# A change to a kernel

A Trainium2 kernel in Tile. Each change is traced through the code before it is run; then its result is given, and at the end why.

## The inputs

From the reference program:

~~~python
D_MODEL = 1024
BATCH = 1
SEQ = 256
DEPTH = 2
GRID_W = 64
CTX_LEN = 256
N_MIXERS = 2
HEAD_DIM = 64
DA_HEADS = D_MODEL // (2 * HEAD_DIM)
NA_HEADS = D_MODEL // HEAD_DIM
NA_WIN_ROWS = 8
NA_WIN_COLS = 16
D_FF = ((8 * D_MODEL + 3 * 256 - 1) // (3 * 256)) * 256
ROPE_THETA = 10000.0
Q_BLOCK = 128
EPS = 1e-6
DEPTH_2 = 1
D_CONV = D_MODEL
CONV_WIDTH = 3
MLA_HEADS = 8
QK_NOPE = 128
QK_ROPE = 64
V_HEAD = 128
Q_LORA = 256
KV_LORA = 128
MEM_LEN = 256
MEM_HEADS = 4
MEM_HEAD_DIM = D_MODEL // MEM_HEADS
N_EXPERTS = 16
EXPERT_FF = 1024
CAPACITY_FACTOR = 2
IN_COLS = 3 * D_CONV + Q_LORA + KV_LORA + QK_ROPE + 2 * D_MODEL
_drawn_inputs = setup_inputs
def setup_inputs(seed=0):
    out = dict(first_inputs(seed))
    for name, value in second_inputs(seed + 1).items():
        if name != "x":
            out[name + "_2"] = value
    return out
def setup_inputs(seed=0):
    import zlib
    import numpy as np
    out = dict(_drawn_inputs(seed))
    spreads = {}
    factors = {'norm_mix': 2.88,
     'da_lambda_q1': 4.303,
     'da_lambda_k1': 8.0,
     'da_subln': 3.575,
     'na_rpb': 8.0,
     'norm_mix_g_2': 2.962,
     'conv_b_2': 5.307,
     'q_norm_g_2': 8.0,
     'kv_norm_g_2': 8.0,
     'b_gate_2': 5.979,
     'norm_mem_g_2': 8.0,
     'norm_memkv_g_2': 8.0,
     'norm_moe_g_2': 3.894,
     'norm_final_g_2': 2.828}
    for name, (base, spread) in spreads.items():
        noise = np.random.default_rng([zlib.crc32(name.encode()), seed]).standard_normal(out[name].shape)
        drawn = base * np.exp(spread * noise) if base else spread * noise
        out[name] = __import__('jax').numpy.asarray(drawn.astype(out[name].dtype))
    for name, factor in factors.items():
        out[name] = (out[name] * factor).astype(out[name].dtype)
    return out
~~~

## The kernel

This version passes the check below. Parts that the changes do not touch are left out, as marked.

~~~python
from contextlib import ExitStack
import numpy as np
import concourse.bass as bass
import concourse.tile as tile
from concourse import mybir
F32 = mybir.dt.float32
BF16 = mybir.dt.bfloat16
F32R = mybir.dt.float32r
AF = mybir.ActivationFunctionType
ALU = mybir.AluOpType
AX = mybir.AxisListType
PSUM = bass.MemoryType.PSUM
DRAM = bass.MemoryType.DRAM
P = 128
D = 1024
KD = 8
FF = 2816
NB = FF // P
EPS = 1e-6
LAM_INIT = 0.8 - 0.6 * float(np.exp(-0.3 * 0))
# ... lines 21 to 27 stand in the diff
         ("da_subln", 1), ("norm_final_g_2", 8)]
_VOFF = {}
_n = 0
for _name, _r in _VECS:
    _VOFF[_name] = _n
    _n += _r
NVEC = _n
def _consts():
    f = np.float32
    ident = np.eye(P, dtype=f)
# ... lines 38 to 53 left out
    ones = np.ones((P, P), f)
# ... lines 55 to 59 left out
    slots = np.tile(np.arange(1, CAP + 1, dtype=f)[None, :], (P, 1))
    parts = [("ident", ident), ("ones", ones), ("tri", tri), ("slots", slots),
# ... lines 62 to 66 left out
    return np.ascontiguousarray(np.concatenate([a for _, a in parts], axis=1)), off
_CONST, _COFF = _consts()
_CCUT = (0, _COFF["cos"][0], _COFF["c2"][0], _CONST.shape[1])
def _bcast_rows(ap, n):
    return bass.AP(tensor=ap.tensor, offset=ap.offset, ap=[[0, P], [1, n]])
# ... lines 72 to 80 stand in the diff
        self.src, self.r0, self.nk, self.c0, self.ncol, self.uses, self.late = src, r0, nk, c0, ncol, uses, late
        self.view, self.item, self.ready = None, 0, 0.0
class _Item:
    def __init__(self, fn, raw=None, views=()):
        self.fn, self.raw, self.views, self.got, self.low, self.done = fn, raw, list(views), [], [], False
class _H:
    pass
def _body(tc, I, out, dbg=None):
    nc = tc.nc
    ctx = ExitStack()
    cnt = [0]
    def T(pool, shape, dt=F32, tag=None, bufs=None):
        cnt[0] += 1
        kw = {} if bufs is None else {"bufs": bufs}
        SZ[(pool.name, tag)] = (max(SZ.get((pool.name, tag), (0, 0))[0], int(np.prod(shape[1:])) * 4), bufs or pool.bufs)
        return pool.tile(shape, dt, tag=tag, name=f"{tag}_{cnt[0]}", **kw)
    def pool(stack, name, bufs=1, **kw):
        return stack.enter_context(tc.tile_pool(name=name, bufs=bufs, reuse_waits="tile", **kw))
    with ctx:
        ctx.enter_context(tc.manual_schedule())
        dram = ctx.enter_context(tc.tile_pool(name="dram", bufs=1, space=DRAM))
        cp = pool(ctx, "cp")
        small = pool(ctx, "small", 8)
        pss = ExitStack()
        ps_s = pool(pss, "ps_s", 2, space=PSUM)
        ps_po = pool(pss, "ps_po", 1, space=PSUM)
        PS = {"mm": pool(pss, "ps_mm", 3, space=PSUM), "t": pool(pss, "ps_t", 2, space=PSUM)}
# ... lines 108 to 113 left out
        h_l = T(cp, [P, KD, 256], tag="h_l")
        nc.gpsimd.memset(negh, -0.5)
        def C(name):
            a, b = _COFF[name]
            g = sum(a >= c for c in _CCUT[1:])
            return cst[g][:, a - _CCUT[g]:b - _CCUT[g]]
# ... lines 120 to 123 left out
        def copy_alt(dst, src):
            alt[0] += 1
            if alt[0] % 2:
                nc.scalar.activation(dst, src, AF.Copy)
            else:
                nc.vector.tensor_copy(dst, src)
        def tp_tile():
            return T(PS["t"], [P, 512], tag="tp")
        def mm_tile():
            return T(PS["mm"], [P, 512], tag="mm")
        def s_tile():
            return T(ps_s, [P, 512], tag="s")
# ... lines 136 to 140 left out
        W = {}
        clock = [0.0]
        later = []
        side = {"queue": [], "active": [], "done": 0, "since": 0, "acc": 0.0, "quantum": 1.0, "stagger": 3}
        def defer(us, fn):
            later.append((clock[0] + us, fn))
        def run_later(force=False):
            while True:
                due = [x for x in later if force or x[0] <= clock[0]]
# ... lines 150 to 199 left out
        state = {"load": 0, "live": 0, "busy": 0, "item": 0, "dma": 0.0, "late": 0, "hold": False, "strict": True, "used": 0}
        raws, lates = [], []
        extra_loads, spare = [], []
        drip = [0, 0]
        def add(fn, raw=None, views=()):
            it = _Item(fn, raw, views)
            if raw is not None:
                lst = lates if raw.late else raws
                if not lst or lst[-1] is not raw:
                    raw.item = len(items)
                    lst.append(raw)
            items.append(it)
            if drip[0] and raw is not None and not raw.late:
                drip[1] += 1
                if drip[1] % drip[0] == 0:
                    pour(1)
# ... lines 216 to 250 left out
        def split_next(it):
            rv = it.views[len(it.got)](it.raw.view)
# ... lines 253 to 259 left out
            def low():
                if low in it.low:
                    it.low.remove(low)
                    nc.vector.tensor_sub(lv, rv, hv.bitcast(F32))
                    it.raw.uses -= 1
                    if it.raw.uses == 0:
                        state["live"] -= 1
# ... lines 267 to 293 left out
        def mm3(ps, lhs, rhs, first, last):
            lh, ll = lhs
            rh, rl = rhs
            nc.tensor.matmul(ps, lh, rh, start=first, stop=False)
            nc.tensor.matmul(ps, lh, rl, start=False, stop=False)
            nc.tensor.matmul(ps, ll, rh, start=False, stop=last)
            spend(0.65 if ps.shape[1] > 256 else 0.33)
        class Op:
# ... lines 302 to 305 left out
            def pop(self):
                key, fn = self.steps.pop(0)
                self.todo.remove(key)
                fn()
            def need(self, k=None, s=None):
                while (self.nk if k is None else k + 1) > len(self.hi) and not self.todo:
                    clock[0] += 0.2
                    run_later()
                for i in sorted(self.owed):
                    if k is None or i <= k:
                        self.owed[i]()
                while self.todo if k is None else (s, k) in self.todo:
                    if self.steps:
                        self.pop()
# ... lines 320 to 322 left out
            def pace(self, us, step):
                def one():
                    if self.steps:
                        self.pop()
                        if self.steps:
                            defer(step, one)
                defer(us, one)
            def at(self, k, t0, n):
                return self.hi[k][:, t0:t0 + n], self.lo[k][:, t0:t0 + n]
        def add_B(src, r0, nk, c0, ncols, X, t0, nt, sink, first=False):
            def run(hls, m0, first=False):
                pss_ = [mm_tile() for _ in hls]
                segs = [(t, 256) for t in range(0, nt, 256)] if first else [(0, nt)]
                if not first:
                    X.need()
                for t, n in segs:
# ... lines 339 to 344 stand in the diff
                for j, ps in enumerate(pss_):
                    sink(m0 + j, ps[:, :nt])
            for cc in range(0, ncols, 256):
                raw = _Raw(src, r0, nk, c0 + cc, 256, 2)
                vs = [lambda v, j=j: v[:, :, j * P:(j + 1) * P] for j in range(2)]
                if first and cc == 0:
# ... lines 351 to 354 left out
        def add_A(src, r0, nk, c0, ncols, X, toks, sink):
            def run(hls, cc):
                X.need()
                for t in toks:
                    ps = mm_tile()
# ... lines 360 to 363 left out
            for cc in range(0, ncols, 256):
                vs = [lambda v, k0=k0: v[:, k0:min(k0 + 4, nk), :] for k0 in range(0, nk, 4)]
                add(lambda hls, cc=cc: run(hls, cc), _Raw(src, r0, nk, c0 + cc, 256, len(vs)), vs)
        def add_R(src, r0, nk, X, R, final, first=False):
            def run_first(hls, m0):
                n = 256 * len(R.streams)
                pss_ = [mm_tile() for _ in hls]
# ... lines 371 to 374 left out
                for j, ps in enumerate(pss_):
                    for s in range(len(R.streams)):
                        R.sink(m0 + j, s, ps[:, s * 256:s * 256 + 256], final)
            def run(hls, m0, segs, per, last):
                X.need()
                if last:
                    state["hold"] = True
                for gi, (t0, n) in enumerate(segs):
                    for j in range(len(hls) * per):
                        hv, lv = hls[j // per]
                        ps = tp_tile() if last and (j + gi) % 2 == 0 else mm_tile()
# ... lines 386 to 393 left out
            nt = 256 * len(R.streams)
# ... lines 395 to 407 left out
        def power(ms):
            r = T(small, list(ms.shape), tag=f"rstd{ms.shape[1]}", bufs=4)
            nc.gpsimd.tensor_tensor(r, ms, negh[:, :ms.shape[1]], ALU.pow)
            return r
        def mean_eps(ss, width, eps=EPS):
            ms = T(small, list(ss.shape), tag=f"ms{ss.shape[1]}", bufs=4)
            nc.vector.tensor_scalar(ms, ss, 1.0 / width, eps, ALU.mult, ALU.add)
            return ms
        def columns(pc, c, sqs, first=True, last=True):
            for i in range(2):
                for n, sq in enumerate(sqs):
                    nc.tensor.matmul(pc[:, c + i:c + i + 1], sq[:, i * P:(i + 1) * P], C("ones")[:, 0:1],
                                     start=(n == 0), stop=(n == len(sqs) - 1))
        def diagonals(r):
            dgs = []
            for i in range(2):
                dg = T(W["wk"], [P, P], tag="dg", bufs=2)
                nc.vector.tensor_scalar(dg, C("ident"), r[:, i:i + 1], None, ALU.mult)
# ... lines 426 to 429 left out
                nc.tensor.matmul(ps[:, i * P:(i + 1) * P], C("ones"), dg, start=True, stop=True)
# ... lines 431 to 456 left out
        def later_low(X, k, fn, us):
            def low():
                if X.owed.pop(k, None):
                    fn()
# ... lines 461 to 468 left out
        def direct(h, A, X, dst=None):
            def fn(k):
# ... lines 471 to 475 left out
                def low():
                    nc.vector.scalar_tensor_tensor(ol, h(k), A(k), oh.bitcast(F32), ALU.mult, ALU.subtract)
                    X.todo.remove((0, k))
# ... lines 479 to 490 left out
        class Residual:
# ... lines 492 to 514 left out
            def squares(self, m, s):
                hb = self.streams[s][:, m, :]
                for v in range(2 if self.scale2 else 1):
# ... lines 518 to 521 left out
                    else:
                        sq = T(W["wk"], [P, 256], tag="sq", bufs=4)
# ... lines 524 to 528 left out
            def finish(self, s):
# ... lines 530 to 559 left out
        MX = Op()
# ... lines 561 to 575 left out
                    nc.tensor.transpose(ps[:, t * P:(t + 1) * P], mem[:, t, k * P:(k + 1) * P], C("ident"))
# ... lines 577 to 596 left out
        def ada_steps(l, r):
            A = _H()
            def step(raw, k):
                if k == 0:
                    A.bt = T(wk, [P, 512], tag="adab")
                    nc.gpsimd.memset(A.bt, 0.0)
                    ab = I["ada_b"]
                    for j in range(4):
                        nc.gpsimd.dma_start(A.bt[32 * j:32 * j + 2, :], bass.AP(
                            tensor=ab.tensor, offset=ab.offset + l * 6144 + r * 2048 + j * 512,
                            ap=[[0, 2], [1, 512]]))
                    A.ps = mm_tile()
                for j in range(4):
                    nc.tensor.matmul(A.ps[32 * j:32 * j + 32, :], scT[:, k, :], raw[:, 0, j * 512:(j + 1) * 512],
                                     start=(k == 0), stop=(k == KD - 1))
                spend(0.9)
                if k == KD - 1:
                    A.row = A.bt
                    nc.vector.tensor_add(A.row, A.ps, A.bt)
                    defer(1.0, fin)
            def fin():
                pt = tp_tile()
                for s in range(4):
                    nc.tensor.transpose(pt[:, s * P:(s + 1) * P], A.row[:, s * P:(s + 1) * P], C("ident"))
                nc.vector.tensor_copy(
                    modT[:, l, r * 16:(r + 1) * 16, :].rearrange("p (j s) t -> p s j t", s=4),
                    pt.rearrange("p (s j t) -> p s j t", s=4, j=4)[:, :, :, 0:2])
            return [(lambda raw, k=k: step(raw, k), _Raw(I["ada_w"][l], k * P, 1, r * 2048, 2048, 1, True))
                    for k in range(KD)]
        bg = []
# ... lines 627 to 653 left out
        def start_x(s):
# ... lines 655 to 660 left out
            for i in range(2):
                dg = T(hidm, [P, P], tag="dg0", bufs=4)
                nc.vector.tensor_scalar(dg, C("ident"), r[:, i:i + 1], None, ALU.mult)
# ... lines 664 to 680 left out
        extra_loads.extend([lambda s=s: load_x(s) for s in (None, 0, 1)])
        add(start_mem)
        mk = [lambda c=c: add_B(wmkv, 0, KD, c, 256, MX, 0, 256, lambda m, ps: sink_mk(m + c // P, ps), first=True)
# ... lines 684 to 713 left out
        R = None
        for l in range(2):
# ... lines 716 to 754 left out
            def diff_unit(A, g, hh, qb):
                q_t, k_t, v_t = A.kv[g]
                at = A.at
                k0 = 0 if qb < 2 else 256
# ... lines 759 to 786 left out
                    nc.tensor.transpose(pt[:, kt * P:(kt + 1) * P], pp[:, kt * P:(kt + 1) * P], C("ident"))
# ... lines 788 to 791 left out
                po = T(ps_po, [P, 512], tag="po")
# ... lines 793 to 798 left out
                ss = T(small, [P, 1], tag="oss")
# ... lines 800 to 809 left out
                nc.tensor.transpose(pt2[:, :P], on, C("ident"))
                yield 1
                nc.scalar.activation(A.oT[:, 2 * g + hh, qb * P:(qb + 1) * P], pt2[:, :P], AF.Copy, scale=sub8)
            def neighbour_unit(A, g, pr, qb, share):
# ... lines 814 to 817 left out
                nm = T(small, [P, 2], tag="nm")
                sm = T(small, [P, 2], tag="sm")
                j0 = 2 - 2 * qb
                S = [s_tile() for _ in range(2)]
# ... lines 822 to 831 left out
                for a in range(2):
                    nc.scalar.activation(e[:, a, :], S[a], AF.Exp, bias=nm[:, a:a + 1], accum_out=sm[:, a:a + 1])
                yield 1
                r = T(small, [P, 2], tag="r")
                nc.vector.reciprocal(r, sm)
                for a in range(2):
                    nc.vector.tensor_scalar(e[:, a, :], e[:, a, :], r[:, a:a + 1], None, ALU.mult)
                yield 1
                for a in range(2):
                    pt = tp_tile()
                    for kt in range(4):
                        nc.tensor.transpose(pt[:, kt * P:(kt + 1) * P], e[:, a, kt * P:(kt + 1) * P], C("ident"))
                    yield 1
                    copy_alt(share.pT[:, a, :, qb * P:(qb + 1) * P], pt.rearrange("p (k q) -> p k q", k=4))
# ... lines 846 to 848 left out
                po = T(ps_po, [P, 512], tag="po")
                for kt in range(4):
                    for a in range(2):
                        c0 = (2 * pr + a) * 64
                        nc.tensor.matmul(po[64 * a:64 * a + 64, :256], v_t[:, kt, c0:c0 + 64],
                                         share.pT[:, a, kt, :], start=(kt == 0), stop=(kt == 3))
                yield 1
                copy_alt(A.oT[:, 2 * g + pr, :], po[:, :256])
            add(start_attn)
            if l == 1:
                bg += ada_steps(1, 2)
                drip[0] = DRIP[1]
# ... lines 861 to 867 stand in the diff
                def start_group(g=g, A=A, NL=NL, l=l, base=base, per=per):
                    if g >= 2:
                        drain(base + per * (g - 1))
                    if l == 0:
                        A.kv[g] = (T(A.at, [P, 2, NL], tag="q"), T(A.at, [P, 2, 512], tag="k"),
# ... lines 873 to 877 left out
                def load_bias(g=g, A=A):
# ... lines 879 to 886 left out
                    nc.gpsimd.tensor_add(bv, bv, C("mask")[:, None, :].to_broadcast([P, 24, 64]))
                add(start_group)
                if l == 0:
                    add_B(wq, 0, KD, g * 256, 256, X, 0, 512,
                          lambda m, ps, g=g, A=A: rope(A, A.kv[g][0], m, ps, 0.125), first=(g == 0))
                    add_B(wq, 0, KD, D + g * 256, 256, X, 0, 512,
                          lambda m, ps, g=g, A=A: rope(A, A.kv[g][1], m, ps, 1.0))
                else:
                    add_B(wq, 0, KD, D + g * 256, 256, X, 0, 512,
                          lambda m, ps, g=g, A=A: copy_alt(A.kv[g][1][:, m, :], ps), first=(g == 0))
                    add(load_bias)
                    add_B(wq, 0, KD, g * 256, 256, X, 0, 256,
                          lambda m, ps, g=g, A=A: nc.scalar.activation(A.kv[g][0][:, m, :], ps, AF.Copy, scale=0.125))
                add_A(wq, 0, KD, 2 * D + g * 256, 256, X, range(4),
                      lambda c, t, ps, g=g, A=A: copy_alt(A.kv[g][2][:, t, :], ps))
                def queue_units(g=g, A=A, l=l):
                    run_later(True)
                    side["quantum"], side["stagger"] = PACE[l]
                    if l == 0:
                        for hh in range(2):
                            for qb in range(4):
                                side["queue"].append(diff_unit(A, g, hh, qb))
                    else:
                        for pr in range(2):
                            sh = _H()
# ... lines 912 to 917 stand in the diff
            for k0, k1 in ((0, 6), (6, 8)):
                O = Op()
                def start_o(k0=k0, k1=k1, O=O, A=A, NL=NL, l=l, base=base, per=per):
                    if k0 == 0:
                        drain(base + per * 3)
                    else:
                        drain()
                    for k in range(k0, k1):
# ... lines 926 to 928 left out
                add_R(wo, k0 * P, k1 - k0, O, R, k1 == KD, k0 == 0)
            add(lambda A=A: A.ap.close())
            Fh = _H()
            X = Op(nst, width=NL)
            R.next = next_stage(l, 4, "norm_ffn", 24, X)
            def start_ffn(l=l, Fh=Fh):
                Fh.s = ExitStack()
                Fh.p = pool(Fh.s, f"hid{l}")
                if l == 0:
# ... lines 938 to 942 left out
                    defer(20, lambda: nc.gpsimd.memset(rep, 0.0))
                    for hh in range(16):
                        defer(24 + 3 * hh, lambda hh=hh: line(hh))
                    defer(80, lambda: nc.gpsimd.tensor_copy(rep[:, 1:8, :],
                                                            rep[:, 0:1, :].to_broadcast([112, 7, 128])))
                    for a in range(8):
                        defer(85 + 3 * a, lambda a=a: nc.gpsimd.dma_start(rpb_d[:, a * 8:(a + 1) * 8, :], rep))
            if l == 1:
                add(flush)
            add(start_ffn)
            wgu = I["ffn_w_gate_up"][l]
            wdn = I["ffn_w_down"][l]
# ... lines 955 to 961 stand in the diff
                Hd = Op(n=nf)
                def start_part(Hd=Hd, Fh=Fh, NL=NL, nf=nf):
                    hh_ = T(Fh.p, [P, KD, NL], F32R, tag="hhi")
                    hl_ = T(Fh.p, [P, KD, NL], F32R, tag="hlo")
                    Hd.t = hh_, hl_
                    Hd.sg = {}
# ... lines 968 to 970 left out
                for fp in range(0, nf, 2):
                    def sink_g(m, ps, fp=fp, Hd=Hd, Fh=Fh, NL=NL):
                        g = Hd.sg[fp + m] = T(Fh.p, [P, NL], tag="sg", bufs=3)
                        nc.scalar.activation(g, ps, AF.Silu)
                    def sink_u(m, ps, fp=fp, Hd=Hd):
                        f = fp + m
                        g = Hd.sg[f]
                        nc.vector.tensor_mul(g, g, ps)
                        def high():
                            nc.scalar.activation(hh_[:, f, :], g, AF.Copy)
                            Hd.hi.append(hh_[:, f, :])
                            Hd.lo.append(hl_[:, f, :])
                            later_low(Hd, f, lambda: nc.vector.tensor_sub(Hd.lo[f], g, Hd.hi[f].bitcast(F32)), 0.8)
                        hh_, hl_ = Hd.t
                        defer(0.5, high)
                    add_B(wgu, 0, KD, (f0 + fp) * P, 256, X, 0, NL, sink_g, first=(f0 == 0 and fp == 0))
                    add_B(wgu, 0, KD, FF + (f0 + fp) * P, 256, X, 0, NL, sink_u)
                add_R(wdn, f0 * P, nf, Hd, R, f0 + nf == NB, True)
            add(lambda Fh=Fh, l=l: (Fh.s.close() if l == 0 else None, dbg and dbg(nc, f"h{l}", h_l)))
        assert not bg
        drip[0] = 0
        win = I["w_in_2"][0]
        B2 = _H()
        X = Op(1)
        gg = T(small, [P, KD], tag="gg", bufs=1)
        def start_second():
            nc.vector.tensor_mul(gg, vec("norm_mix_g_2", 0, 8), vec("norm_final", 0, 8))
            B2.xs = ExitStack()
            xw = pool(B2.xs, "xw", 1, side="right")
# ... lines 1000 to 1002 left out
            R.ready = direct(lambda k: h_l[:, k, :], lambda k: gg[:, k:k + 1], X,
                             lambda k: (xt[:, k, 0], xt[:, k, 1]))
            B2.rest = None
# ... lines 1006 to 1026 left out
        R.next = next_second
        B2.start = start_second
# ... lines 1029 to 1053 left out
        MM, ew = _H(), {}
# ... lines 1055 to 1057 left out
        def sink_cq(m, ps, X_=CQ):
# ... lines 1059 to 1064 left out
            sq = sqs[name, k] = T(B2.cvp, [P, 256], tag="cvy")
# ... lines 1066 to 1078 left out
        def sink_ck(m, ps):
# ... lines 1080 to 1083 left out
            def fin():
                while B2.rest:
                    B2.rest.pop(0)()
                for name, n, dst in (("q_norm_g_2", 2, B2.rq), ("kv_norm_g_2", 1, B2.rk)):
                    ps = s_tile()
                    columns(ps, 256, [sqs[name, k] for k in range(n)])
                    ms = T(small, [P, 2], tag="msq", bufs=2)
# ... lines 1091 to 1114 left out
        raw = _Raw(win, 0, KD, 3 * D + 256, 192, 2)
# ... lines 1116 to 1172 left out
        raw = _Raw(I["w_ukv_2"][0], 0, 1, 0, 2048, 2)
        for hf in range(2):
            add(lambda hls, hf=hf: ukv_part(hls, hf), raw, [lambda v, hf=hf: v[:, :, hf * 1024:(hf + 1) * 1024]])
        def head_unit(pl, scores, scale, outs):
# ... lines 1177 to 1186 left out
            for a in range(2):
                nc.scalar.activation(e[:, a, :], S[:, a, :], AF.Exp, bias=nm[:, a:a + 1], scale=scale,
                                     accum_out=sm[:, a:a + 1])
# ... lines 1190 to 1204 left out
            for o in outs:
                po = T(ps_po, [P, 512], tag="po")
# ... lines 1207 to 1230 left out
        for mp in range(0, KD, 2):
# ... lines 1232 to 1235 left out
            def s_gc(m, ps, tl=tl, mp=mp):
# ... lines 1237 to 1242 left out
                f = mp + m
                def taps():
                    nc.scalar.activation(y, pr[:, 0:256], AF.Identity, scale=vec("conv_w_2", f),
                                         bias=vec("conv_b_2", f))
                    for w in (1, 2):
                        nc.vector.scalar_tensor_tensor(y, pr[:, w:w + 256], vec("conv_w_2", w * 8 + f), y,
                                                       ALU.mult, ALU.add)
                    nc.gpsimd.tensor_mul(y, y, B2.rB)
                defer(1.4, taps)
                tl["y", m] = y
            def s_gb(m, ps, tl=tl):
                y = tl["y", m]
                nc.vector.tensor_mul(y, y, ps)
                defer(0.5, lambda: split_x(y, 256, Z))
            add_B(win, 0, KD, mp * P, 256, X, 0, 256, s_xc)
            add_B(win, 0, KD, 2 * D + mp * P, 256, X, 0, 256, s_gc)
            add_B(win, 0, KD, D + mp * P, 256, X, 0, 256, s_gb)
        gates(3520, 0, "m1")
        add(lambda: B2.xs.close())
        add_B(I["w_conv_out_2"][0], 0, KD, 0, D, Z, 0, 256,
              lambda m, ps: nc.vector.tensor_mul(B2.m1[:, m, :], B2.m1[:, m, :], ps))
        def s_mla(m, ps):
# ... lines 1265 to 1267 left out
            defer(0.8, lambda: split_x(t, 256, Y))
        add(drain)
        add_B(I["w_mla_out_2"][0], 0, KD, 0, D, OM, 0, 256, s_mla)
        def start_mix():
            ew["x"] = pool(ctx, "ewX", 2, side="right")
            MM.x = [T(ew["x"], [P, KD, 256], F32R, tag="ew") for _ in range(2)]
# ... lines 1274 to 1277 left out
        R2.ready = direct(lambda k: h_l[:, k, :], lambda k: vec("norm_mem_g_2", k), XM,
                          lambda k: (MM.x[0][:, k, :], MM.x[1][:, k, :]))
        MM.rB = None
        def next_mem(s, ps, ss):
            def then():
                r = T(W["wk"], [P, 256], tag="rBm", bufs=1)
                nc.scalar.activation(r, ps[:, :256], AF.Copy, scale=1.0 / 16)
# ... lines 1285 to 1294 stand in the diff
                return
            name, e, q = order[ne[0]]
            n = ne[0]
# ... lines 1298 to 1316 stand in the diff
            nc.gpsimd.dma_start(MM.vm, vmem_d)
            MM.wr = T(W["wk"], [P, KD, 3, NE], tag="wr", bufs=1)
            nc.gpsimd.memset(MM.wr, 0.0)
            nc.gpsimd.dma_start(MM.wr[:, :, 1, :], I["w_router_2"][0].rearrange("(k p) e -> p k e", p=P))
            MM.qm = {}
            ew["e"] = pool(ctx, "ewE", N_EARLY, side="right")
            state["dma"] = max(state["dma"], clock[0]) + 6.3
            defer(SPARE[0], lambda: spare.extend([load_e] * N_EARLY))
        def sink_mq(hd, m, ps):
            if m == 0:
                MM.qm[hd] = T(MM.p, [P, 2, 256], tag="qm", bufs=2)
            while MM.rB is None:
                clock[0] += 0.3
                run_later()
            nc.vector.tensor_mul(MM.qm[hd][:, m, :], ps, MM.rB)
        add(start_mem_attn)
        for hd in range(4):
            add_B(I["w_mem_q_2"][0], 0, KD, hd * 256, 256, XM, 0, 256,
                  lambda m, ps, hd=hd: sink_mq(hd, m, ps),
                  first=(hd == 0))
            def queue_mem(hd=hd):
                if hd == 0:
                    OM.hi, OM.lo = [], []
                side["quantum"], side["stagger"] = PACE[3]
                def scores(S):
                    for qb in range(2):
                        for k in range(2):
                            nc.tensor.matmul(S[:, qb, :], MM.qm[hd][:, k, qb * P:(qb + 1) * P],
                                             MM.km[:, 2 * hd + k, :], start=(k == 0), stop=(k == 1))
# ... lines 1346 to 1356 stand in the diff
                    nc.tensor.matmul(MM.pl[:, :2 * NE], h_l[:, m, t * P:(t + 1) * P],
                                     MM.wr[:, m, 1 - t:3 - t].rearrange("p a e -> p (a e)"),
                                     start=(m == 0 and t == 0), stop=(m == KD - 1 and t == 1))
# ... lines 1360 to 1375 stand in the diff
                OM.need()
                O.hi, O.lo = OM.hi[k0:k1], OM.lo[k0:k1]
            add(start_mo)
            add_R(I["w_mem_out_2"][0], k0 * P, k1 - k0, O, R3, fin, k0 == 0)
        add(flush)
        run_items()
        if dbg:
            dbg(nc, "x3", h_l)
        while spare:
            spare.pop(0)()
# ... lines 1386 to 1405 stand in the diff
        mx = T(m0, [P, 2], tag="mx")
        nc.vector.tensor_reduce(mx, pl, AX.X, ALU.max, negate=True)
        nc.vector.tensor_mul(mx, mx, r)
        aff = T(m0, [P, 2, NE], tag="aff")
        sx = T(m0, [P, 2], tag="sx")
# ... lines 1411 to 1439 stand in the diff
        for t in range(2):
            nc.tensor.transpose(pm[:, t * NE:(t + 1) * NE], selT[:, t * P:(t + 1) * P], C("ident")[:NE, :NE])
        sel = T(m0, [P, 2, NE], tag="sel")
        nc.vector.tensor_copy(sel, pm[:, :2 * NE].rearrange("p (t e) -> p t e", t=2))
        pc = mm_tile()
# ... lines 1445 to 1451 stand in the diff
        HE = NE // 2
        def slots(h):
            for t in range(2):
# ... lines 1455 to 1463 stand in the diff
                    for src in (xnh, xnl):
                        nc.tensor.matmul(ps[:, :256], src[:, t, k * P:(k + 1) * P],
                                         S1[:, t, h * HE:(h + 1) * HE].rearrange("p e c -> p (e c)"),
                                         start=(i == 0), stop=(i == 3))
                        i += 1
                if k % 2:
                    nc.scalar.activation(xg[h][:, k, :], ps[:, :256], AF.Copy, scale=vec("norm_moe_g_2", k))
# ... lines 1471 to 1533 stand in the diff
                    nc.tensor.matmul(py[32 * g:32 * g + 32, :256],
# ... lines 1535 to 1572 stand in the diff
    lam = np.concatenate([np.asarray(inputs[n], np.float32).reshape(1, 64) for n in (
        "da_lambda_q1", "da_lambda_k1", "da_lambda_q2", "da_lambda_k2")], axis=1)
    return np.ascontiguousarray(np.concatenate([np.concatenate(rows, axis=0).T,
                                                np.broadcast_to(lam, (P, 256))], axis=1))
_INS = ['x', 'c', 'ctx', 'c_ctx', 'ada_w', 'ada_b', 'norm_mix', 'norm_ffn', 'da_wqkv', 'da_lambda_q1',
# ... lines 1578 to 1581 left out
        'w_mem_out_2', 'norm_moe_g_2', 'w_router_2', 'w_exp_gate_2', 'w_exp_up_2', 'w_exp_down_2',
        'norm_final_g_2']
def kernel(**inputs):
# ... lines 1585 to 1594 left out
    out = nc.dram_tensor("out_0_dram", (1, 256, D), F32, kind="ExternalOutput").ap()
# ... lines 1596 to 1599 left out
~~~

## The check

Each version is built for the chip and then run in the instruction-level simulator with its race detector on. The run must end, and the outputs must be finite and agree with the reference within bounds. A version can fail by a data race, a semaphore race, a deadlock, NaN or inf, wrong values, a read of memory that it has not written, or a refusal by the build. The simulator fills memory that was never written with NaN and refuses most reads of bytes that still belong to an earlier tile. Tile gives a tile its slot at its first write; tiles of one tag take their slots in the order in which the code first writes them, while other ready work may be reordered; a deadlock over slots is found when the kernel is built. The race detector takes semaphore waits and drains, with what follows from them, as order. Queue order serves between TensorE's matmuls and transposes, except in the row-tile case below; on another engine it does not order a compute instruction's write after an earlier compute instruction's read, whatever the distance. It also counts as data races, when nothing orders them, two engines on one PSUM bank and 32-partition quadrant, reads included; two matmuls from different row tiles of one tiling mode into one bank and quadrant; and two Pool instructions in which different Q7 cores both read or both write the same 16 partitions, the cores being counted from each operand's start partition. A wait on an engine's compute instruction covers its earlier compute instructions. Most reads of SBUF or PSUM bytes last written under another tensor's name are refused, padding included.

## Change 1, to the kernel above

~~~diff
--- before.py
+++ after.py
@@ -21,7 +21,7 @@
 NE = 16
 CAP = 32
 N_RAW, N_ADA, N_SPLIT = 3, 2, 4
-N_EARLY, N_LATE = 7, (2, 4)
+N_EARLY, N_LATE = 8, (1, 4)
 _VECS = [("norm_mix", 16), ("norm_ffn", 16), ("norm_final", 8), ("norm_mix_g_2", 8),
          ("conv_w_2", 24), ("conv_b_2", 8), ("q_norm_g_2", 2), ("kv_norm_g_2", 1),
          ("b_gate_2", 16), ("norm_mem_g_2", 8), ("norm_memkv_g_2", 8), ("norm_moe_g_2", 8),
@@ -72,9 +72,10 @@
 DBG = [0]
 SZ = {}
 HOLD = 1.6
+HK = 5
 SPARE = [4.0, 6.0]
 FIN = 6.0
-DRIP = [6, 4]
+DRIP = [3, 4]
 PACE = [(1.25, 3), (1.4, 3), (1.2, 4), (0.7, 5)]
 class _Raw:
     def __init__(self, src, r0, nk, c0, ncol, uses, late=False):
@@ -339,6 +340,8 @@
                     for k in range(nk):
                         if first:
                             X.need(k, (t0 + t) // 256)
+                            if t + n == nt and k == HK:
+                                state["hold"] = False
                         for ps, (hv, lv) in zip(pss_, hls):
                             mm3(ps[:, t:t + n], (hv[:, k, :], lv[:, k, :]), X.at(k, t0 + t, n), k == 0, k == nk - 1)
                 state["hold"] = False
@@ -861,7 +864,7 @@
             if l == 0:
                 add(flush)
                 drip[0] = 1
-                bg += ada_steps(0, 1) + ada_steps(0, 2) + ada_steps(1, 0)
+                bg += ada_steps(0, 1)
             base = n_units[0]
             per = 8 if l == 0 else 4
             for g in range(4):
@@ -912,6 +915,8 @@
                             for qb in range(2):
                                 side["queue"].append(neighbour_unit(A, g, pr, qb, sh))
                 add(queue_units)
+                if l == 0 and g == 1:
+                    bg += ada_steps(0, 2)
             n_units[0] += 4 * per
             R = Residual(streams[:nst], lambda m, s, l=l: modT[:, l, 16 + m, s:s + 1])
             wo = I["da_wo"][0] if l == 0 else I["na_wo"][0]
@@ -955,7 +960,7 @@
             R = Residual(streams[:nst], lambda m, s, l=l: modT[:, l, 40 + m, s:s + 1],
                          (lambda m: vec("norm_final", m)) if l else None)
             if l == 0:
-                bg += ada_steps(1, 1)
+                bg += ada_steps(1, 0) + ada_steps(1, 1)
                 drip[0] = DRIP[0]
             for f0 in range(0, NB, 8):
                 nf = min(8, NB - f0)
@@ -1285,10 +1290,12 @@
                 MM.rB = r
             scale_chain(ps, ss[0], D, then)
         R2.next = next_mem
-        early = []
-        rest = ["x"] * 2 + ["p"] * 3 + ["b"] * N_LATE[1] + ["a"] * N_LATE[0] + ["h"]
+        early = {}
+        rest = ["x"] + ["m"] * N_LATE[1] + ["p"] * 3 + ["a"] * N_LATE[0] + ["h"]
         first = ["e"] * N_EARLY + rest
-        cycle = ["e"] * 4 + ["l"] + ["e"] * (N_EARLY - 4) + rest
+        cycle = ["e"] * 4 + ["x"] + ["e"] * (N_EARLY - 4) + rest
+        first += ["g", "k"] + cycle
+        cycle += ["l", "l"]
         ne = [0]
         def load_e():
             if ne[0] == len(order):
@@ -1298,19 +1305,21 @@
             ne[0] += 1
             k = first[n] if n < len(first) else cycle[(n - len(first)) % len(cycle)]
             down = name == "w_exp_down_2"
-            raw = T(ew[k], [P, KD, 256] if down else [P, 2, D], tag={"l": "ewl", "h": "h_l"}.get(k, "ew"))
+            raw = T(ew[k], [P, KD, 256] if down else [P, 2, D], tag={"l": "ewl", "h": "h_l", "g": "xg1"}.get(k, "ew"), bufs=2 if k == "l" else None)
             state["dma"] += 2.9
             src = I[name][0, e]
             src = src[:, q * 256:(q + 1) * 256] if down else src[q * 256:(q + 1) * 256, :]
-            nc.sync.dma_start(raw, src.rearrange("(k p) c -> p k c", p=P))
-            early.append(raw)
+            (nc.gpsimd if n < N_EARLY else nc.sync).dma_start(raw, src.rearrange("(k p) c -> p k c", p=P))
+            early[name, e, q] = raw
         order = [(n, e, q) for e in range(NE) for n in ("w_exp_gate_2", "w_exp_up_2", "w_exp_down_2")
                  for q in range(4)]
+        order.insert(first.index("k"), order.pop(3))
         def start_mem_attn():
             if dbg:
                 dbg(nc, "x2", h_l)
             B2.ss.close()
-            mp_ = MM.p = pool(B2.s, "mp")
+            MM.s = ExitStack()
+            mp_ = MM.p = pool(MM.s, "mp")
             MM.km = T(mp_, [P, 8, 256], tag="km")
             MM.vm = T(mp_, [P, 2, D], tag="vm")
             nc.gpsimd.dma_start(MM.km, kmem_d)
@@ -1346,11 +1355,26 @@
                 side["queue"].append(head_unit(MM.p, scores, 1.0, [
                     lambda kt, d2=d2: MM.vm[:, kt, hd * 256 + d2 * P:hd * 256 + (d2 + 1) * P] for d2 in range(2)]))
             add(queue_mem)
-        add(lambda: spare.extend([load_e] * 2))
+        add(lambda: spare.append(load_e))
         R3 = Residual(streams[:1])
         MO = _H()
+        turned = []
+        h_t = None
+        def turn(ps, k, t):
+            nc.tensor.transpose(ps[:, k % 4 * P:k % 4 * P + P], h_l[:, k, t * P:(t + 1) * P], C("ident"))
         def logit(m):
             def go():
+                nonlocal h_t
+                if h_t is None:
+                    h_t = T(ew["x"], [P, 2, D], tag="ew")
+                if m % 4 == 3 and not turned:
+                    for t in range(2):
+                        ps = s_tile()
+                        for k in range(4):
+                            turn(ps, k, t)
+                        turned.append(ps)
+                    defer(0.8, lambda: (nc.scalar.activation(h_t[:, 0, :512], turned[0], AF.Copy),
+                                        nc.vector.tensor_copy(h_t[:, 1, :512], turned[1])))
                 if m == 0:
                     MM.pl = T(ps_po, [P, 512], tag="po")
                 for t in range(2):
@@ -1360,16 +1384,35 @@
             if m == 0:
                 nc.vector.tensor_mul(MM.wr[:, :, 1, :], MM.wr[:, :, 1, :], vec("norm_moe_g_2", 0, 8)[:, :, None].to_broadcast([P, KD, NE]))
             defer(0.6, go)
+            if m == KD - 2:
+                defer(0.9, first_sums)
         R3.each = logit
-        def next_moe(s, ps, ss):
-            MO.r = power(mean_eps(ss[0], D))
-        R3.next = next_moe
+        sums = []
+        def column(i, sq, **kw):
+            nc.tensor.matmul(sums[i][:, 0:1], sq[:, i * P:(i + 1) * P], C("ones")[:, 0:1], **kw)
+        def first_sums():
+            acc, sq = R3.acc[0, 0], R3.sq[0, 0][0]
+            sums.extend(mm_tile() for _ in range(2))
+            for i in range(2):
+                column(i, acc, start=True, stop=False)
+                column(i, sq, start=False, stop=False)
+        def last_sums(s):
+            ms = T(small, [P, 2], tag="ms2", bufs=4)
+            for i in range(2):
+                column(i, R3.sq[0, 0][1], start=False, stop=True)
+            for i in range(2):
+                nc.vector.tensor_scalar(ms[:, i:i + 1], sums[i][:, 0:1], 1.0 / D, EPS, ALU.mult, ALU.add)
+            MO.r = power(ms)
+        R3.finish = last_sums
         for k0, k1 in ((0, 6), (6, 8)):
             fin = k1 == KD
             O = Op()
             def start_mo(O=O, k0=k0, k1=k1, fin=fin):
                 if fin:
                     drain()
+                    MM.s.close()
+                    ew["m"] = pool(ctx, "ewM", N_LATE[1], side="right")
+                    spare.extend([load_e] * N_LATE[1])
                 else:
                     while len(OM.hi) < k1:
                         tick()
@@ -1386,20 +1429,19 @@
         B2.s.close()
         rings.close()
         ew["p"] = pool(ctx, "ewP", 3)
-        m0 = ew["l"] = pool(ctx, "m0")
-        mk = pool(ctx, "mk", 2)
+        m0 = ew["l"] = ew["g"] = pool(ctx, "m0")
         ew["a"] = pool(ctx, "ewA", N_LATE[0])
-        ew["b"] = pool(ctx, "ewB", N_LATE[1])
+        mk_s = ExitStack()
+        ew["k"] = pool(mk_s, "ewK")
         ew["h"] = cp
-        for _ in range(3 + sum(N_LATE)):
+        for _ in range(3 + N_LATE[0]):
             load_e()
-        turned = []
-        for c in range(2):
-            for t in range(2):
-                ps = s_tile() if c else tp_tile()
-                for k in range(4):
-                    nc.tensor.transpose(ps[:, k * P:(k + 1) * P], h_l[:, c * 4 + k, t * P:(t + 1) * P], C("ident"))
-                turned.append((c, t, ps))
+        pst = []
+        for t in range(2):
+            ps = tp_tile()
+            for k in range(4, 8):
+                turn(ps, k, t)
+            pst.append(ps)
         load_e()
         r = MO.r
         pl = MM.pl[:, :2 * NE].rearrange("p (t e) -> p t e", t=2)
@@ -1411,29 +1453,41 @@
         for t in range(2):
             nc.scalar.activation(aff[:, t, :], pl[:, t, :], AF.Exp, scale=r[:, t:t + 1],
                                  bias=mx[:, t:t + 1], accum_out=sx[:, t:t + 1])
-        xnh = T(m0, [P, 2, D], F32R, tag="xnh")
-        xnl = T(m0, [P, 2, D], F32R, tag="ewl")
-        def high(c, t, ps):
-            nc.scalar.activation(xnh[:, t, c * 512:(c + 1) * 512], ps, AF.Copy, scale=r[:, t:t + 1])
-        def low(c, t, ps):
-            s = slice(c * 512, c * 512 + 512)
-            nc.vector.scalar_tensor_tensor(xnl[:, t, s], ps, r[:, t:t + 1], xnh[:, t, s].bitcast(F32),
-                                           ALU.mult, ALU.subtract)
-        for x in turned:
-            high(*x)
+        nc.scalar.activation(h_t[:, 0, 512:], pst[0], AF.Copy)
+        nc.vector.tensor_copy(h_t[:, 1, 512:], pst[1])
         nc.vector.reciprocal(sx, sx)
         nc.vector.tensor_mul(aff, aff, sx[:, :, None].to_broadcast([P, 2, NE]))
         pa = mm_tile()
         for t in range(2):
             nc.tensor.transpose(pa[:NE, t * P:(t + 1) * P], aff[:, t, :], C("ident"))
-        low(*turned[0])
         wkA = T(m0, [NE, 256], tag="wkA")
-        nc.vector.tensor_copy(wkA, pa[:NE, :256])
+        xg = [T(m0, [P, KD, 256], tag="xg0"), None]
+        xnh = T(m0, [P, 2, D], F32R, tag="ewl", bufs=2)
+        xnl = T(m0, [P, 2, D], F32R, tag="ewl", bufs=2)
+        for c in range(2):
+            for t in range(2):
+                s = slice(c * 512, c * 512 + 512)
+                x = xg[0][:, 4 * c + 2 * t:4 * c + 2 * t + 2, :].rearrange("p k n -> p (k n)")
+                nc.scalar.activation(x, h_t[:, t, s], AF.Copy, scale=r[:, t:t + 1])
+                nc.scalar.activation(xnh[:, t, s], x, AF.Copy)
+                nc.gpsimd.tensor_sub(xnl[:, t, s], x, xnh[:, t, s].bitcast(F32))
+        pss.close()
+        PS["mm"] = pool(ctx, "pe_mm", 3, space=PSUM)
+        PS["t"] = pool(ctx, "pe_t", 1, space=PSUM)
+        ps_o = pool(ctx, "pe_o", 1, space=PSUM)
+        po = [T(ps_o, [P, 2, 512], tag=f"po{c}") for c in range(2)]
+        def seed(c, t):
+            nc.tensor.matmul(po[c][:, t], C("ident"), h_t[:, t, c * 512:(c + 1) * 512], start=True, stop=False)
+        seed(0, 0)
+        seed(0, 1)
+        seed(1, 0)
         assert CAP == 4 * 8
+        left = pa[:NE, :256]
         for _ in range(4):
             m8 = T(m0, [NE, 8], tag="m8", bufs=2)
-            nc.vector.max(m8, wkA)
-            nc.vector.match_replace(wkA, m8, wkA, -1.0)
+            nc.vector.max(m8, left)
+            nc.vector.match_replace(wkA, m8, left, -1.0)
+            left = wkA
         selT = T(m0, [NE, 256], tag="selT")
         nc.vector.tensor_scalar(selT, wkA, 0.0, None, ALU.is_lt)
         pm = mm_tile()
@@ -1445,7 +1499,6 @@
         nc.tensor.matmul(pc[:, 0:NE], C("tri"), sel[:, 0, :], start=True, stop=True)
         nc.tensor.matmul(pc[:, NE:2 * NE], C("ones"), sel[:, 0, :], start=True, stop=False)
         nc.tensor.matmul(pc[:, NE:2 * NE], C("tri"), sel[:, 1, :], start=False, stop=True)
-        low(*turned[1])
         slot = T(m0, [P, 2, NE], tag="slot")
         nc.vector.tensor_mul(slot, sel, pc[:, :2 * NE].rearrange("p (t e) -> p t e", t=2))
         S1 = T(m0, [P, 2, NE, CAP], F32R, tag="S1")
@@ -1455,9 +1508,10 @@
                 nc.vector.tensor_tensor(S1[:, t, h * HE:(h + 1) * HE],
                                   slot[:, t, h * HE:(h + 1) * HE, None].to_broadcast([P, HE, CAP]),
                                   C("slots")[:, None, :].to_broadcast([P, HE, CAP]), ALU.is_equal)
-        xg = [T(m0, [P, KD, 256], tag=f"xg{h}") for h in range(2)]
-        def gather(h):
-            for k in range(KD):
+        for _ in range(2):
+            load_e()
+        def gather(h, k0=0, k1=KD):
+            for k in range(k0, k1):
                 ps = mm_tile()
                 i = 0
                 for t in range(2):
@@ -1471,63 +1525,70 @@
                 else:
                     nc.vector.tensor_scalar(xg[h][:, k, :], ps[:, :256], vec("norm_moe_g_2", k), None, ALU.mult)
         slots(0)
-        low(*turned[2])
-        low(*turned[3])
-        gather(0)
-        slots(1)
-        def product(ps, lhs):
+        def product(ps, lhs, name, e, first=False):
             for q in range(4):
-                rv = early.pop(0)
+                if first and q:
+                    gather(0, 2 * q, 2 * q + 2)
+                rv = early.pop((name, e, q))
                 for kk in range(2):
                     k = 2 * q + kk
                     for j in range(4):
                         nc.tensor.matmul(ps[32 * j:32 * j + 32, :256], lhs(k), rv[:, kk, j * 256:(j + 1) * 256],
                                          start=(k == 0), stop=(k == KD - 1))
                 load_e()
-        def ends(c):
-            s = slice(c * 512, c * 512 + 512)
-            nc.vector.tensor_mul(h_t[:, :, s], po[c],
-                                 gout[:, None, s].to_broadcast([P, 2, 512]))
+        def scatter(e, c, sgT, yh, yl):
+            last = e == NE - 1
+            for y in (yh, yl):
+                for t in range(2):
+                    nc.tensor.matmul(po[c // 2][:, t, c % 2 * 256:c % 2 * 256 + 256], sgT[:, t * P:(t + 1) * P], y,
+                                     start=False, stop=(last and c % 2 == 1 and y is yl))
+            if last and c % 2:
+                for t in range(2):
+                    sq = T(mk, [P, 512], BF16, tag="ea")
+                    nc.scalar.activation(sq, po[c // 2][:, t], AF.Square, accum_out=ss[:, t, c // 2:c // 2 + 1])
+        due = None
+        gather(0, 0, 2)
         for e in range(NE):
             def token(k):
                 return xg[e // HE][:, k, e % HE * CAP:(e % HE + 1) * CAP]
+            if e == 2:
+                xg[1] = T(m0, [P, KD, 256], tag="xg1")
+                gather(1)
             ps = mm_tile()
-            product(ps, token)
+            product(ps, token, "w_exp_gate_2", e, e == 0)
+            if e == 0:
+                mk_s.close()
+                mk = pool(ctx, "mk", 2)
             a = T(mk, [P, 256], tag="ea")
             nc.scalar.activation(a, ps[:, :256], AF.Silu)
             if e == 0:
-                gather(1)
-                h_t = T(m0, [P, 2, D], tag="xnh")
-                for c, t, ps in turned:
-                    copy_alt(h_t[:, t, c * 512:(c + 1) * 512], ps)
-                pss.close()
-                PS["mm"] = pool(ctx, "pe_mm", 3, space=PSUM)
-                PS["t"] = pool(ctx, "pe_t", 1, space=PSUM)
-                ps_o = pool(ctx, "pe_o", 1, space=PSUM)
-                po = [T(ps_o, [P, 2, 512], tag=f"po{c}") for c in range(2)]
-                for c, t, _ in turned:
-                    nc.tensor.matmul(po[c][:, t], C("ident"),
-                                     h_t[:, t, c * 512:(c + 1) * 512], start=True, stop=False)
-                load_e()
+                seed(1, 1)
             ps = mm_tile()
-            product(ps, token)
+            product(ps, token, "w_exp_up_2", e)
+            if e == 0:
+                slots(1)
             nc.vector.tensor_mul(a, a, ps[:, :256])
+            if e == NE - 1:
+                o_t = T(m0, [P, 2, D], tag="xg1")
             pt = tp_tile()
             for c in range(2):
                 nc.tensor.transpose(pt[:, c * P:(c + 1) * P], a[:, c * P:(c + 1) * P], C("ident"))
             aT = T(mk, [P, 2, P], tag="eaT")
             copy_alt(aT, pt[:, :256].rearrange("p (c q) -> p c q", c=2))
             sg = T(mk, [P, 2, 4, CAP], tag="esg", bufs=1)
-            for t in range(2):
-                nc.vector.tensor_scalar(sg[:, t], S1[:, t, e, None, :].bitcast(F32).to_broadcast([P, 4, CAP]),
-                                        aff[:, t, e:e + 1], None, ALU.mult)
+            nc.vector.tensor_copy(sg, S1[:, :, e, None, :].bitcast(F32).to_broadcast([P, 2, 4, CAP]))
+            sg = sg.rearrange("p t j c -> p t (j c)")
             pg = tp_tile()
             for t in range(2):
-                nc.tensor.transpose(pg[:, t * P:(t + 1) * P], sg[:, t].rearrange("p j c -> p (j c)"), C("ident"))
-            sgT = T(mk, [P, 256], tag="sgT", bufs=1)
+                nc.tensor.transpose(pg[:, t * P:(t + 1) * P], sg[:, t], C("ident"))
+            for t in range(2):
+                nc.tensor.matmul(pg[:, 256:257], sg[:, t], aff[:, t, e:e + 1], start=(t == 0), stop=(t == 1))
+            sgT = T(mk, [P, 256], F32R, tag="sgT")
             copy_alt(sgT, pg[:, :256])
+            wsl = T(mk, [P, 1], tag="wsl")
+            nc.vector.tensor_copy(wsl, pg[:, 256:257])
             for c in range(4):
-                rv = early.pop(0)
+                rv = early.pop(("w_exp_down_2", e, c))
                 py = mm_tile()
                 for k in range(KD):
                     g = k % 4
@@ -1535,38 +1596,33 @@
                                      aT[:, k % 2, (k // 2) * 32:(k // 2) * 32 + 32],
                                      rv[:, k, :], start=(k < 4), stop=(k >= 4))
                 load_e()
-                y = T(mk, [P, 256], tag="ey")
-                if e < NE - 1:
-                    copy_alt(y, py[:, :256])
-                else:
-                    nc.vector.tensor_copy(y, py[:, :256])
-                    if c == 3:
-                        ends(0)
-                for t in range(2):
-                    nc.tensor.matmul(po[c // 2][:, t, c % 2 * 256:c % 2 * 256 + 256], sgT[:, t * P:(t + 1) * P], y,
-                                     start=False, stop=(e == NE - 1 and c % 2 == 1))
-                if e == NE - 1 and c % 2:
-                    sq = T(m0, [P, 2, 512], tag="xg1")
-                    for t in range(2):
-                        nc.scalar.activation(sq[:, t], po[c // 2][:, t], AF.Square, accum_out=ss[:, t, c // 2:c // 2 + 1])
+                yh = T(mk, [P, 256], F32R, tag="eyh")
+                nc.scalar.activation(yh, py[:, :256], AF.Copy, scale=wsl)
+                yl = T(mk, [P, 256], F32R, tag="eyl")
+                nc.vector.scalar_tensor_tensor(yl, py[:, :256], wsl, yh.bitcast(F32), ALU.mult, ALU.subtract)
+                if due:
+                    scatter(*due)
+                due = (e, c, sgT, yh, yl)
             if e == NE - 2:
                 gout = T(m0, [P, D], tag="xg0")
                 for c in range(2):
                     ps = mm_tile()
                     for k in range(4):
-                        dg = T(mk, [P, P], tag="dgo")
+                        dg = T(mk, [P, P], tag="ea")
                         nc.vector.tensor_scalar(dg, C("ident"), vec("norm_final_g_2", c * 4 + k), None, ALU.mult)
                         nc.tensor.matmul(ps[:, k * P:(k + 1) * P], C("ones"), dg, start=True, stop=True)
                     nc.scalar.activation(gout[:, c * 512:(c + 1) * 512], ps, AF.Copy)
                 ss = T(small, [P, 2, 2], tag="ss4", bufs=1)
+        nc.vector.tensor_mul(o_t[:, :, :512], po[0], gout[:, None, :512].to_broadcast([P, 2, 512]))
+        scatter(*due)
         ssum = T(small, [P, 2], tag="ss2")
         nc.vector.tensor_reduce(ssum, ss, AX.X, ALU.add)
         rs = power(mean_eps(ssum, D))
         for t in range(2):
-            nc.scalar.activation(h_t[:, t, :512], h_t[:, t, :512], AF.Copy, scale=rs[:, t:t + 1])
-            nc.vector.scalar_tensor_tensor(h_t[:, t, 512:], po[1][:, t], rs[:, t:t + 1],
+            nc.scalar.activation(o_t[:, t, :512], o_t[:, t, :512], AF.Copy, scale=rs[:, t:t + 1])
+            nc.vector.scalar_tensor_tensor(o_t[:, t, 512:], po[1][:, t], rs[:, t:t + 1],
                                            gout[:, 512:], ALU.mult, ALU.mult)
-            nc.sync.dma_start(out[0, t * P:(t + 1) * P, :], h_t[:, t, :])
+            nc.sync.dma_start(out[0, t * P:(t + 1) * P, :], o_t[:, t, :])
 def _vecs(inputs):
     rows = [np.asarray(inputs[n], np.float32).reshape(-1, P) for n, _ in _VECS]
     rows += [np.asarray(inputs[n], np.float32).reshape(8, P) for n in ("c", "c_ctx")]
~~~

### Trace

1. Hunks in order.
 - `N_EARLY, N_LATE = 8, (1, 4)`, `HK`, `DRIP = [3, 4]`: pool sizes and pacing.
 - add_B: `hold` is cleared at k == 5 of the last segment.
 - `bg`: `ada_steps(0, 2)` moves after g == 1, `ada_steps(1, 0)` moves to the first FFN.
 - Loader: kinds x, m, p, a, h, g, k, l; `early` is a dict; one order entry moves; the first 8 DMAs go on Pool.
 - `mp` gets its own stack `MM.s`, closed in the final `start_mo`; `ewM` opens on the right.
 - `logit` transposes h_l chunks 0..3 early into s tiles and then into `h_t` (ewX). `first_sums`/`last_sums` replace the finish.
 - Tail: xnh/xnl under tag `ewl`, scratch in xg[0], `pss.close()` earlier, seeds earlier, top-8 reading PSUM `pa`, gathers interleaved, weights through `wsl`, `scatter` delayed by one, output in `o_t`.

2. Load indices. `rest` has 10 entries. `first` is e at 0-7, x 8, m 9-12, p 13-15, a 16, h 17, g 18, k 19, then 19 cycle entries, 20-38. After that the cycle has 21 entries, with l first at 58 and 59. `order.insert(19, order.pop(3))` puts gate0 q3 at 19. The order is g0q0-2 (0-2), u0 (3-6), d0 (7-10), g1 (11-14), u1 (15-18), g0q3 (19), d1 (20-23). Loads issued before the experts: 8+1, 4 m, 4, 1, 2 = 20. Each kind finds its pool open: m opens just before its four entries are queued, and g and k after `m0` and `ewK`.

3. Do slots cycle? Consumption i issues load 19+i.
 - First trips: loads 20, 21, 22 take the slots of 0, 1, 2. Load 23 follows the consumption of 19 and needs slot 3, freed by the next consumption, whose data was loaded long before. It only waits.
 - Load 24 is x, issued after u0q0. Its slot is h_t's, freed by `seed(1, 1)`, earlier in the code. Load 29 takes that of 8.
 - Middle: load 39 follows the consumption of 18 and waits for 20; 57 waits for 38. Neither consumption needs the waiting load.
 - Loads 58 and 59 come in e == 3, after `gather(1)` at e == 2 has released xnh and xnl.
 - Last: `ne[0] == len(order)` returns. Dict keys match the consumer, so the moved entry cannot swap weights. No cycle of waits appears.

4. ewX has two slots. MM.x[0] and [1] leave after mem_q; h_t and load 8 take one each, in either order. h_t's halves are written from `turned` (columns 0..511) and `pst` (512..1023), and every seed reads a written part. `go` runs 0.6 after m == 3, so h_l chunks 0..3 have their final sink ahead of it. Load 17 takes tag `h_l` after the last `turn` in the code.

5. Is `xg1` read too early or lost? Load 18 (u1 q3) uses it until the end of e == 1; xg[1] begins at e == 2; o_t is first written after the last token read of e == 15. xg[0] is scratch at rows 4c+2t..+2, covering 0..7 once. Pool reads those rows, then `gather` overwrites them, a tracked WAR. gout takes xg0 at e == 14, after the last reader at e == 7.

6. `product(..., e == 0)`: chunks 0-1 are gathered first, then 2-3, 4-5, 6-7 before q = 1, 2, 3. The product bank plus rotating gather tiles fit three mm slots. `mk_s.close()` follows the consumption of the k tile, so `mk` reuses finished bytes.

7. The close against `pa`. `pa = mm_tile()` belongs to a pool of `pss`; `pss.close()` comes before `nc.vector.max(m8, left)` with `left = pa[:NE, :256]`. If the new pools are laid from the same base, they put pe_mm at banks 0-2, pe_t at 3 and pe_o at 4-7, while the old mm tiles stood at 3-5, so seed(0, 0) may fall on pa's bank. Can the seed pass the reads? A tile's release depends on all its accessors, and its slot is claimed at a first write; so the seed should wait for the first `max` and `match_replace`. These need only pa's earlier transposes, so no cycle forms. How the builder treats an access after a pool's close is not printed; this is the main residual risk.

8. Operand rules. `max` and `match_replace` read PSUM on VectorE, which may take one PSUM tensor input. Pool's `tensor_sub` touches SBUF only. yl has one PSUM tensor, a pointer scalar and SBUF yh; it depends on yh, so ACT and DVE do not read py's bank together. wkA is wholly written by the first replace.

9. Weighting: sg[:, t] is [P, 128], so `pg[:, 256:257]` becomes the affinity of slot c in each of the four 32-row copies. py's partitions are 32g plus the slot, so wsl scales correctly and sgT's 0/1 copies sum the groups. start at t == 0 clears only bits of pg's bank, and the transposed data is not accumulated onto.

10. po: each [c][:, t] is one bank, started by a full-width seed before any scatter, including (1, 1) in e == 0. `due` keeps two eyh, eyl and sgT tiles, matching bufs 2. Final: scatter(15, 1) runs at c == 2, so po[0] is complete before the o_t product; scatter(15, 3) precedes ssum. sq in BF16 is 1 KiB, as `ea` is, and its sum goes to fp32 ss.

11. Statistics: `first_sums` opens two separate mm banks and `last_sums` closes them with sq[1]. Two held banks leave one mm slot, and the final pass alternates with tp tiles. How acc and sq are filled is left out.

12. `bg`: attention at l == 0 previously carried 24 steps, now 16; the FFN then has 16 at every third `add` with a non-late raw instead of 8 at every sixth. With 27 such adds in the layer 0 attention and its `wo` and 63 in the FFN, nothing is left over into l == 1, and nothing was before. `ada_steps(1, 0)` comes first in that FFN and is complete by its 24th such add. No modulation is read earlier than its steps by the printed counts.

13. Space: ewE +8 KiB, ewA -8 KiB, ewB's 32 KiB become ewM's 32, mk about +2 KiB. Totals and part of what stands in `mp` are left out. OM's storage after `MM.s.close()` is also left out; OM also serves the earlier MLA, which suggests it is outside mp.

14. Weighing: no printed line yields a certain fault. The riskiest new access is pa after `pss.close()`, closed by the release depending on every accessor; next come closing mp before `OM.need()` and the unseen space total. The forecast is a pass, with the build or a stale read as the remaining risk.

Verdict before the run: it passes the check (chance of passing: 69 in 100).

### Result

The version passed the check.

## Why change 1 passed

A near version read memory that it had not written, or went out of bounds:

~~~text
RuntimeError: Attempt to read data for sbuf tensor modT_3_79 (id: 8) accessed memory that's uninitialized
~~~

From that version to this one:

~~~diff
--- before.py
+++ after.py
@@ -864,6 +864,6 @@
             if l == 0:
                 add(flush)
-                drip[0] = 2
-                bg += ada_steps(0, 1) + ada_steps(0, 2)
+                drip[0] = 1
+                bg += ada_steps(0, 1)
             base = n_units[0]
             per = 8 if l == 0 else 4
@@ -916,4 +916,6 @@
                                 side["queue"].append(neighbour_unit(A, g, pr, qb, sh))
                 add(queue_units)
+                if l == 0 and g == 1:
+                    bg += ada_steps(0, 2)
             n_units[0] += 4 * per
             R = Residual(streams[:nst], lambda m, s, l=l: modT[:, l, 16 + m, s:s + 1])
~~~

The decider is code: `drip[1] % drip[0] == 0` pours one background step per `drip[0]` calls of `add` with a non-late raw, and `ada_steps` writes `modT` only in `fin`, deferred after its eighth step. `Residual` for layer 0 attention reads `modT[:, l, 16 + m, s:s + 1]`, rows made by `ada_steps(0, 1)`, and its `R.next`, the norm of the FFN, reads rows 32 to 39, made by `ada_steps(0, 2)`.

Each group makes five such calls (two for each `add_B`, one for `add_A`), but the first `add_B` makes only one, so four groups make 19. This version keeps `drip[0] = 1`: the eight steps of `ada_steps(0, 1)` are poured by the eighth such call, inside the second group. After g == 1 all eight are poured, so `bg += ada_steps(0, 2)` joins an empty `bg`. All eight of those steps follow in the last two groups, before the `wo` raws.

The near version had `drip[0] = 2` and 16 steps: the 19 calls of the groups pour nine and the 8 of `wo` four more, so `ada_steps(0, 1)` is complete but `ada_steps(0, 2)` has only five of its eight steps by the end of `wo`. Its message, `modT_3_79` uninitialized, fits. It names the tensor and no column, but by this count the first bad read is likely of rows 32 on, which `R.next` reads for the layer 0 FFN; rows 16 to 31 are complete before the `wo` sinks. The check that it was uninitialized comes from the message; `pour` and `Residual.sink` are left out. The protecting line is `drip[0] = 1`.

On a chip. No chip run of this version is shown, and a pass in the simulator leaves that open.

The trace in hindsight. The forecast was right. Step 12 looked at the deciding place but gave only totals for layer 0 and never tested the attention drip against the first read of rows 32 on. Its "No modulation is read earlier than its steps by the printed counts" is false as a closure: layer 1's 19 group calls at every fourth pour 5 of the eight steps of `ada_steps(1, 2)` and its 8 `wo` calls 2 more, so the eighth stands in the code behind the first read of layer 1's rows 32 on. Left-out lines must cover the rest. Step 5's "uses it until the end of e == 1" is false: the last reader is the up product, before that expert's down part. Steps 7 and 13 rested on unseen builder behaviour and totals; the pass settles the closed-pool read and the space for the simulator and build.

To carry over. When background work that produces a table is re-paced or requeued, count the steps poured before the first reader of each slice, layer by layer, rather than only the total left over.
